# A change to a kernel

A Trainium2 kernel in raw Bass. Each change is traced through the code before it is run; then its result is given, and at the end why.

## The inputs

From the reference program:

~~~python
D_MODEL = 1024
BATCH = 1
SEQ = 256
DEPTH = 2
GRID_W = 64
CTX_LEN = 256
NA_HEAD_DIM = 64
NA_HEADS = (D_MODEL // 2) // NA_HEAD_DIM
NA_WIDTH = NA_HEADS * NA_HEAD_DIM
NA_KH = 8
NA_KW = 16
ML_HEAD_DIM = 128
ML_HEADS = (D_MODEL // 2) // ML_HEAD_DIM
ML_WIDTH = ML_HEADS * ML_HEAD_DIM
ML_CHUNK = 128
ML_GATE_CAP = 15.0
AB_IN_WIDTH = 3 * NA_WIDTH + 4 * ML_WIDTH + 4 * ML_HEADS
RW_HEAD_DIM = 64
RW_HEADS = D_MODEL // RW_HEAD_DIM
RW_DECAY_LORA = 64
RW_AAA_LORA = 64
RW_GATE_LORA = 160
RW_GN_EPS = 64e-5
D_FF = 4 * D_MODEL
ROPE_BASE = 10000.0
NORM_EPS = 1e-6
DEPTH_2 = 1
CHUNK = 64
CONV_K = 4
GDN_HEADS = D_MODEL // 128
GDN_DK = 128
GDN_DV = 128
GDN_QK = GDN_HEADS * GDN_DK
GDN_V = GDN_HEADS * GDN_DV
GDN_CONV_CH = 2 * GDN_QK + GDN_V
SSD_P = 64
SSD_HEADS = D_MODEL // SSD_P
SSD_G = 2
SSD_N = 128
SSD_INNER = SSD_HEADS * SSD_P
SSD_BC = SSD_G * SSD_N
SSD_CONV_CH = SSD_INNER + 2 * SSD_BC
MIX_WIDTH = GDN_V + SSD_INNER
N_EXPERTS = 32
TOP_K = 4
D_FF_2 = D_MODEL
def setup_inputs(seed=0):
    out = dict(first_inputs(seed))
    for name, value in second_inputs(seed + 1).items():
        if name != "x":
            out[name + "_2"] = value
    return out
def setup_inputs(seed=0):
    import zlib
    import numpy as np
    out = dict(_drawn_inputs(seed))
    spreads = {}
    factors = {'na_q_norm': 8.0,
     'na_k_norm': 8.0,
     'na_rpb': 8.0,
     'ml_head_norm': 3.933,
     'rw_w1': 8.0,
     'rw_w2': 8.0,
     'rw_a0': 3.806,
     'rw_lnx_w': 3.173,
     'rw_lnx_b': 6.42,
     'norm2_g_2': 3.041,
     'ssd_d_2': 8.0}
    for name, (base, spread) in spreads.items():
        noise = np.random.default_rng([zlib.crc32(name.encode()), seed]).standard_normal(out[name].shape)
        drawn = base * np.exp(spread * noise) if base else spread * noise
        out[name] = jnp.asarray(drawn.astype(out[name].dtype))
    for name, factor in factors.items():
        out[name] = (out[name] * factor).astype(out[name].dtype)
    return out
~~~

## The kernel

This version passes the check below. Parts that the changes do not touch are left out, as marked.

~~~python
import math
from contextlib import ExitStack
import numpy as np
import concourse.bass as bass
from concourse import mybir
F32 = mybir.dt.float32
U32 = mybir.dt.uint32
I32 = mybir.dt.int32
BF16 = mybir.dt.bfloat16
F32R = mybir.dt.float32r
ALU = mybir.AluOpType
ACT = mybir.ActivationFunctionType
# ... lines 13 to 38 left out
LEVELS = 7
# ... lines 40 to 63 left out
HALF_LEVELS = LEVELS - 1
N_SMALL = C2_LVL + 2 * HALF_LEVELS
def chunk_table():
# ... lines 67 to 69 left out
    for level in range(HALF_LEVELS):
# ... lines 71 to 134 left out
        self.plan, self.after = [], []
# ... lines 136 to 155 left out
    def take(self, pe):
        i = self.used
        pe.wait_ge(self.loaded[i % SLOTS], 16 * (i // SLOTS + 1))
        self.used += 1
        return self.view(i)
# ... lines 161 to 206 left out
    def take(self, pe, k):
        pe.wait_ge(self.s_low, k + 1)
        return self.parts(k)
# ... lines 210 to 229 left out
        banks = ph.ps("bank", [P, 8, 512])
# ... lines 231 to 513 left out
def turn(g, name, jobs, after=None):
# ... lines 515 to 562 left out
        banks = ph.ps("bank", [P, 8, 512])
# ... lines 564 to 770 left out
def attention(g, proj, qT, kT, catT, bm):
# ... lines 772 to 776 left out
    with Phase(g, "attn") as ph:
# ... lines 778 to 781 left out
        S = ph.ps("scores", [P, 3, 2, 512])
# ... lines 783 to 791 left out
        with nc.Block() as block:
            @block.vector
            def _(dve):
                ch = Chain(dve, own)
                v = nc.vector
                def top(u):
# ... lines 798 to 800 left out
                    if q < 2:
                        lat = S[:, u % 3, :, 256:512]
                        ch.link(v.tensor_tensor(lat, lat, bm[:, 2 * p:2 * p + 2, q, :], ALU.add))
# ... lines 804 to 1212 left out
        banks = ph.ps("bank", [P, BANKS, 512])
# ... lines 1214 to 1428 left out
def rw_chunks(g, scr, low_w, low_a, w2, a2, ctab, b16, pick, rows, y, coef, tables, s_stored):
    nc = g.nc
    M8 = KT
    with Phase(g, "rwkv") as ph:
# ... lines 1433 to 1449 left out
        s_sw, s_sa, s_pc, s_ei, s_at, s_ea = n("w"), n("a"), n("chunk_decay"), n("exp_in"), n("cum_before"), n("exp_a")
# ... lines 1451 to 1460 left out
        lat = lambda i: steps[i][1] >= 2
# ... lines 1462 to 1488 left out
        with nc.Block() as block:
            @block.sync
            def _(sync):
                for i, (d, t) in enumerate(steps):
                    if i:
                        sync.wait_ge(s_til, i)
                    for q, name in enumerate(("k", "kk", "r")):
                        if i == 0:
                            continue
                        if name == "r" and not lat(i):
# ... lines 1499 to 1505 left out
                    if i >= 2 and lat(i - 2):
                        sync.wait_ge(s_y0[1], sum(lat(j) for j in range(i - 1)))
# ... lines 1508 to 1512 left out
            def _(pool):
# ... lines 1514 to 1516 left out
                for i, (d, t) in enumerate(steps):
                    masks = [(m, l) for m in (RB, RK) for l in range(2)] if lat(i) else []
                    incl = small(C2_UP if d == 0 else C2_LO)
                    for k in range(1, HALF_LEVELS):
                        for l in range(2):
                            take(s_l[l] if k == 1 else s_t[l])
                            v.tensor_tensor(Lo[l][:, :, :], L[l][:, :, :],
                                            rep(small(C2_LVL + HALF_LEVELS * d + k), M8), ALU.mult).then_inc(s_lo[l], 1)
# ... lines 1525 to 1531 left out
            def _(pe):
# ... lines 1533 to 1567 left out
                def products(i):
                    A, B, K, R = range(4)
                    jobs = ((A, B, 0, s_pl), (K, A, 3, s_pm), (B, R, 1, s_prb), (K, R, 2, s_prk))
                    for lhs, rh, q, s in jobs[:4 if lat(i) else 2]:
# ... lines 1572 to 1577 left out
                def first_level(i, l):
                    take(s_x0[l])
                    take(s_l[l])
                    if lat(i):
# ... lines 1582 to 1602 left out
                def level_yx(k, l):
# ... lines 1604 to 1609 left out
                    if k < HALF_LEVELS - 1:
# ... lines 1611 to 1621 left out
                def solve(i, l):
                    take(s_yc[l])
                    for m in range(M8):
                        for c in range(2):
                            mm = nc.tensor.matmul(banks[l][cs(c), 0, m * CH:m * CH + CH], Y_of(HALF_LEVELS - 1, l, m)[cs(c), :],
                                                  lanes(at[i % 2][:, :])[cs(c), m, l, :], start=True, stop=True)
                    mm.then_inc(s_w[l], 1)
                    take(s_mvc[l])
                    for m in range(M8):
                        for c in range(2):
                            mm = nc.tensor.matmul(banks[l][cs(c), 2, m * CH:m * CH + CH], Y_of(HALF_LEVELS - 1, l, m)[cs(c), :],
                                                  L[l][cs(c), m, :], start=True, stop=True)
                    mm.then_inc(s_u[l], 1)
                def carry(i):
                    b, k, v = (lanes(x) for x in (bt[i % 2][:, :], kt_[i % 2][:, :], vs[i % 2]))
                    w = lanes(at[i % 2][:, :])
                    for l in range(2):
                        take(s_wc[l])
                    for m in range(M8):
                        for c, l in QUADS:
                            mm = nc.tensor.matmul(banks[c][cs(l), 1, m * CH:m * CH + CH], w[cs(c), m, l, :], b[cs(c), m, l, :],
                                                  start=True, stop=True)
                            if m == M8 - 1 and c != l:
                                mm.then_inc(s_pt[c], 1)
                    for m in range(M8):
                        for c, l in QUADS:
                            if m == 0 and c == l:
                                take(s_uc[l])
                            nc.tensor.matmul(banks[c][cs(l), 3, m * CH:m * CH + CH], b[cs(c), m, l, :], L[l][cs(c), m, :],
                                             start=(m == 0), stop=False, skip_group_check=True)
                    for m in range(M8):
                        for c, l in QUADS:
                            mm = nc.tensor.matmul(banks[c][cs(l), 3, m * CH:m * CH + CH], k[cs(c), m, l, :], v[cs(c), m, l, :],
                                                  start=False, stop=True, skip_group_check=True)
                            if m == M8 - 1 and c != l:
                                mm.then_inc(s_g[c], 1)
                def read(i):
                    w, v = lanes(at[i % 2][:, :]), lanes(vs[i % 2])
                    take(s_mask, 4)
                    for m in range(M8):
                        for c, l in QUADS:
                            mm = nc.tensor.matmul(banks[c][cs(l), 0, m * CH:m * CH + CH], w[cs(c), m, l, :], RB[l][cs(c), m, :],
                                                  start=True, stop=True)
                            if m == M8 - 1 and c != l:
                                mm.then_inc(s_qt[c], 1)
                    for l in range(2):
                        for m in range(M8):
                            for c in range(2):
                                nc.tensor.matmul(banks[l][cs(c), 2, m * CH:m * CH + CH], RB[l][cs(c), m, :],
                                                 L[l][cs(c), m, :], start=(m == 0), stop=False, skip_group_check=True)
                        for m in range(M8):
                            for c in range(2):
                                mm = nc.tensor.matmul(banks[l][cs(c), 2, m * CH:m * CH + CH], RK[l][cs(c), m, :],
                                                      v[cs(c), m, l, :], start=False, stop=False, skip_group_check=True)
                        mm.then_inc(s_y0[l], 1)
                def chunk(i, j):
                    c = order(i)[j]
                    s = st[(2 * i + j) % 3]
                    if not (j and last_of_dir(i)):
                        take(s_ptc[c])
                        if j:
                            take(s_s)
                        for m in range(M8):
                            for l in range(2):
                                mm = nc.tensor.matmul(banks[c][cs(l), 1, m * CH:m * CH + CH], X[c][cs(l), m, :], s[cs(l), m, :],
                                                      start=True, stop=True)
                        mm.then_inc(s_ch, 1)
                    else:
                        take(s_ptc[c])
                        take(s_s)
                    if lat(i):
                        take(s_qtc[c])
                        if not j:
                            for l in range(2):
                                take(s_y0[l])
                        for m in range(M8):
                            for l in range(2):
                                mm = nc.tensor.matmul(banks[l][cs(c), 2, m * CH:m * CH + CH], Lo[c][cs(l), m, :], s[cs(l), m, :],
                                                      start=False, stop=True, skip_group_check=True)
                                if j and m == M8 - 1:
                                    mm.then_inc(s_y[l], 1)
                tables["w2"].wait(pe)
                logits(0, 0)
                tables["a2"].wait(pe)
                logits(0, 1)
                tables["masks"].wait(pe)
                totals(0)
                cumulate(0)
                take(s_til)
                nq = 4 if lat(0) else 3
                for q in range(nq):
                    if q >= 2:
                        turned(0, q - 2, q - 1)
                    turn_in(0, q)
                turned(0, nq - 2, nq)
                for i in range(N):
                    nxt = i + 1 < N
                    take(s_s)
                    products(i)
                    first_level(i, 0)
                    first_level(i, 1)
                    for l in range(2):
                        take(s_m[l])
                    if nxt:
                        logits(i + 1, 0)
                    for k in range(1, HALF_LEVELS):
                        level_t(k, 0)
                        level_t(k, 1)
                        if nxt and k == 1:
                            logits(i + 1, 1)
                        if nxt and k == 2:
# ... lines 1733 to 1744 stand in the diff
                    for l in range(2):
                        solve(i, l)
                    carry(i)
                    if lat(i):
                        read(i)
                    chunk(i, 0)
                    for c in range(2):
                        take(s_gc[c])
                    nq = (4 if lat(i + 1) else 3) if nxt else 0
                    if nxt:
                        take(s_til)
                        turn_in(i + 1, 0)
                    chunk(i, 1)
                    for q in range(1, nq):
                        if q >= 2:
                            turned(i + 1, q - 2, q - 1)
                        turn_in(i + 1, q)
                    if nxt:
                        turned(i + 1, nq - 2, nq)
                    if lat(i):
                        for l in range(2):
                            take(s_yo[l])
            @block.scalar
            def _(act):
                take = Take(act)
                exp_of = lambda q: tr[:, q, :, :].rearrange("p a b -> p (a b)")
                def sigmoid(i, which):
                    dst, s, done = ((at, s_wl, s_sw), (bt, s_al, s_sa))[which]
                    for j in range(2):
                        take(s)
                        nc.scalar.activation(dst[i % 2][:, j * 512:j * 512 + 512], banks[j][:, 3, :], ACT.Sigmoid).then_inc(done, 1)
                def decay(i):
                    take(s_tot)
                    nc.scalar.activation(pc[i % 2][:, :, :], banks[0][:, 3, 0:16].rearrange("p (a b) -> p a b", b=2),
                                         ACT.Exp, scale=-DECAY).then_inc(s_pc, 1)
                def exps(i):
                    for j in range(2):
                        take(s_cum)
                        sl = slice(j * 512, j * 512 + 512)
                        nc.scalar.activation(exp_of(1)[:, sl], banks[j][:, 3, :], ACT.Exp, scale=DECAY).then_inc(s_ei, 1)
                        if lat(i):
                            nc.scalar.activation(exp_of(2)[:, sl], banks[j][:, 3, :], ACT.Exp, scale=-DECAY).then_inc(s_ei, 1)
                def exp_a(i):
                    take(s_at)
                    nc.scalar.activation(exp_of(0), at[i % 2][:, :], ACT.Exp, scale=-DECAY).then_inc(s_ea, 1)
                def turned(i, first, last):
                    for q in range(first, last):
                        take(s_tr, 2)
                        nc.scalar.copy(tr[:, q, 4:8, :], banks[1][:, (3, 0)[q % 2], :].rearrange("p (a b) -> p a b", a=4))\
                            .then_inc(s_tra, 1)
                def copy(dst, src, ready, done):
                    take(ready)
                    nc.scalar.copy(dst, heads(src)).then_inc(done, 1)
                for name in ("w2", "a2", "masks"):
                    tables[name].issue(act)
                act.dma_start(ldk[:, K_, :], scr["k"][steps[0][1]]).then_inc(s_ldk, 16)
                act.dma_start(ldk[:, KK_, :], scr["kk"][steps[0][1]]).then_inc(s_ldk, 16)
                tables["ka"].issue(act)
                sigmoid(0, 0)
                act.dma_start(vs[0], scr["v"][steps[0][1]]).then_inc(s_ldv, 16)
                tables["rk"].issue(act)
                sigmoid(0, 1)
                decay(0)
                exps(0)
                exp_a(0)
                turned(0, 0, 4 if lat(0) else 3)
                for i in range(N):
                    nxt = i + 1 < N
                    if lat(i):
                        for l in range(2):
                            copy(RB[l][:, :, :], banks[l][:, 1, :], s_prb[l], s_rb[l])
                            copy(RK[l][:, :, :], banks[l][:, 2, :], s_prk[l], s_rk[l])
                    for l in range(2):
                        take(s_yr[l])
                        nc.scalar.copy(pair(X[l][:, :, :]), x_both(l)).then_inc(s_xc[l], 1)
                    if nxt:
                        sigmoid(i + 1, 0)
                    for k in range(1, HALF_LEVELS):
                        if nxt:
                            if k == 1:
                                sigmoid(i + 1, 1)
                            if k == 2:
# ... lines 1827 to 1833 stand in the diff
                            nc.scalar.copy(pair(Y[l][:, :, :]), banks[l][:, 1:3, 256:512]).then_inc(s_yc[l], 1)
                            if k < HALF_LEVELS - 1:
                                nc.scalar.copy(pair(X[l][:, :, :]), x_both(l)).then_inc(s_xc[l], 1)
                    for l in range(2):
                        copy(L[l][:, :, :], banks[l][:, 3, :], s_mv[l], s_mvc[l])
                    for l in range(2):
                        copy(lanes(at[i % 2][:, :])[:, :, l, :], banks[l][:, 0, :], s_w[l], s_wc[l])
                    for c in range(2):
                        copy(T[c][:, :, :], banks[c][:, 3, :], s_g[c], s_gc[c])
                    if nxt:
                        turned(i + 1, 0, 4 if lat(i + 1) else 3)
            @block.vector
            def _(dve):
                ch, take = Chain(dve, own), Take(dve)
                v = nc.vector
                def mix_k(i):
                    k = kt_[i % 2][:, :]
                    take(s_sa, 2)
                    take(s_ldk, 16 * (3 if lat(i) else 2))
                    if i == 0:
                        tables["ka"].wait(dve)
                        tables["masks"].wait(dve)
                    ch.link(v.scalar_tensor_tensor(out=k, in0=bt[i % 2][:, :], scalar=-1.0, in1=rows["ka"],
                                                   op0=ALU.add, op1=ALU.mult))
                    ch.link(v.scalar_tensor_tensor(out=k, in0=k, scalar=1.0, in1=ldk[:, K_, :],
                                                   op0=ALU.add, op1=ALU.mult))
                def mix_b(i):
                    ch.link(v.tensor_tensor(bt[i % 2][:, :], bt[i % 2][:, :], ldk[:, KK_, :], ALU.mult))
                def bonus_first(i):
                    ch.link(v.tensor_tensor(rt[:, :], ldk[:, R_, :], kt_[i % 2][:, :], ALU.mult))
                def bonus(i):
                    d, t = steps[i]
                    if i == 2:
                        tables["rk"].wait(dve)
                    ch.link(v.tensor_tensor(rt[:, :], rt[:, :], rows["rk"], ALU.mult))
                    ch.link(v.tensor_reduce(coef[:, d, t - 2, :], rt[:, :].rearrange("p (h d) -> p h d", h=RW_H), AX.X, ALU.add))
                def before(i):
                    for j in range(2):
                        take(s_ei, 2 if lat(i) else 1)
                        sl = slice(j * 512, j * 512 + 512)
                        ch.mark(v.tensor_tensor(at[i % 2][:, sl], banks[j][:, 3, :], at[i % 2][:, sl], ALU.subtract))
                    ch.wait()
                    v.sem_inc(s_at, 1)
                def scale(i):
                    e_a, e_i, e_r = (tr[:, q, :, :].rearrange("p a b -> p (a b)") for q in range(3))
                    a, b, k = at[i % 2][:, :], bt[i % 2][:, :], kt_[i % 2][:, :]
                    ch.mark(v.tensor_tensor(b, b, e_i, ALU.mult))
                    ch.mark(v.tensor_tensor(k, k, e_i, ALU.mult))
                    if lat(i):
                        ch.mark(v.tensor_tensor(rt[:, :], ldk[:, R_, :], e_r, ALU.mult))
                    take(s_ea)
                    ch.mark(v.scalar_tensor_tensor(out=a, in0=e_a, scalar=-1.0, in1=ldk[:, KK_, :], op0=ALU.mult, op1=ALU.mult))
                    ch.wait()
                    v.sem_inc(s_til, 1)
                def turned(i, first, last):
                    for q in range(first, last):
                        take(s_tr, 2)
                        v.tensor_copy(tr[:, q, 0:4, :], banks[0][:, (3, 0)[q % 2], :].rearrange("p (a b) -> p a b", a=4))\
                            .then_inc(s_trd, 1)
                def chain(i, j):
                    c = order(i)[j]
                    new = st[(2 * i + j + 1) % 3][:, :, :]
                    take(s_ch)
                    take(s_gc[c])
                    ch.link(v.tensor_tensor(new, heads(banks[c][:, 1, :]), T[c][:, :, :], ALU.add))
                    v.tensor_tensor(new, new, rep(pc[i % 2][:, :, c], CH, 2), ALU.mult).then_inc(s_s, 1)
                mix_k(0)
                mix_b(0)
                before(0)
                scale(0)
                turned(0, 0, 4 if lat(0) else 3)
                for i, (d, t) in enumerate(steps):
                    nxt = i + 1 < N
                    if i % 4 == 0:
                        v.memset(st[(2 * i) % 3][:, :, :], 0.0).then_inc(s_s, 1)
                    strict_lo, strict_up = (C2_LOS, C2_UPS) if d == 0 else (C2_UPS, C2_LOS)
                    level0 = small(C2_LVL + HALF_LEVELS * d)
                    for l in range(2):
                        take(s_pl[l])
                        ch.link(v.tensor_tensor(Lo[l][:, :, :], heads(banks[l][:, 0, :]), rep(level0, M8), ALU.mult))
# ... lines 1914 to 1921 left out
                    for l in range(2):
                        take(s_xc[l])
                        take.n[s_xc[l].name] += HALF_LEVELS - 2
                        v.tensor_copy(pair(Y[l][:, :, :]), banks[l][:, 1:3, 256:512]).then_inc(s_yc[l], 1)
                    for k in range(1, HALF_LEVELS):
# ... lines 1927 to 1931 left out
                        if nxt:
# ... lines 1933 to 1938 left out
                            if k == 4 and lat(i + 1):
                                bonus_first(i + 1)
                    if nxt and lat(i + 1):
# ... lines 1942 to 1951 left out
                    if lat(i):
# ... lines 1953 to 1963 left out
                    if lat(i):
# ... lines 1965 to 1972 left out
                    if nxt:
                        turned(i + 1, 1, 4 if lat(i + 1) else 3)
# ... lines 1975 to 2050 left out
        banks = ph.ps("bank", [P, 5, 512])
# ... lines 2052 to 2230 left out
def gd_chunks(g, feat, ktok, vtok, beta, ga, cums, og, table):
    nc = g.nc
    with Phase(g, "gdn") as ph:
# ... lines 2234 to 2246 left out
        levels = ph.sb("levels", [P, HALF_LEVELS, CH])
        masks = Fetch(g, "ldgdn", [(ident[:, :], table[:, C2_ID * CH:C2_ID * CH + CH]),
                                   (levels[:, :, :].rearrange("p k c -> p (k c)"),
                                    table[:, C2_LVL * CH:(C2_LVL + HALF_LEVELS) * CH])])
# ... lines 2251 to 2270 left out
        with nc.Block() as block:
# ... lines 2272 to 2276 left out
            def _(dve):
# ... lines 2278 to 2339 left out
                for k in range(HALF_LEVELS):
                    for i in range(2):
# ... lines 2342 to 2345 left out
                        else:
                            take(s_xc[i])
                            take.n[s_xc[i].name] += HALF_LEVELS - 1
                            v.tensor_copy(pair(Y[i][:, :, :]), banks[i][:, 0:2, 256:512]).then_inc(s_yc[i], 1)
                for i in range(2):
                    take(s_yc[i], HALF_LEVELS)
# ... lines 2352 to 2381 left out
            def _(pool):
# ... lines 2383 to 2403 left out
                for k in range(1, HALF_LEVELS):
# ... lines 2405 to 2408 left out
            def _(act):
# ... lines 2410 to 2431 left out
                for k in range(1, HALF_LEVELS):
# ... lines 2433 to 2454 left out
            def _(pe):
# ... lines 2456 to 2489 left out
                def level_yx(k, i):
# ... lines 2491 to 2502 left out
                    for m in range(M8):
                        for c in range(2):
                            mm = nc.tensor.matmul(banks[i][other(m, c), 2, m * CH:m * CH + CH], T_of(i, m)[other(m, c), :],
                                                  X[i][other(m, c), m, :], start=False, stop=(k == HALF_LEVELS - 1),
# ... lines 2507 to 2542 left out
                for k in range(1, HALF_LEVELS):
# ... lines 2544 to 2746 left out
        banks = ph.ps("bank", [P, 4, 512])
# ... lines 2748 to 3466 left out
def block2(g, a, out):
    nc = g.nc
    mod = lambda j, t: g.mods[0][:, 8 * j:8 * j + 8, 0]
    with ExitStack() as outer:
# ... lines 3471 to 3522 left out
        S = rounded_alias(nc, acc)
# ... lines 3524 to 3647 left out
~~~

## The check

Each version is built for the chip and then run in the instruction-level simulator with its race detector on. The run must end, and the outputs must be finite and agree with the reference within bounds. A version can fail by a data race, a semaphore race, a deadlock, NaN or inf, wrong values, a read of memory that it has not written, or a refusal by the build. The simulator fills memory that was never written with NaN and refuses most reads of bytes that still belong to an earlier tile. The race detector takes semaphore waits and drains, with what follows from them, as order. Queue order serves between TensorE's matmuls and transposes, except in the row-tile case below; on another engine it does not order a compute instruction's write after an earlier compute instruction's read, whatever the distance. It also counts as data races, when nothing orders them, two engines on one PSUM bank and 32-partition quadrant, reads included; two matmuls from different row tiles of one tiling mode into one bank and quadrant; and two Pool instructions in which different Q7 cores both read or both write the same 16 partitions, the cores being counted from each operand's start partition. A wait on an engine's compute instruction covers its earlier compute instructions. Most reads of SBUF or PSUM bytes last written under another tensor's name are refused, padding included.

## Change 1, to the kernel above

~~~diff
--- before.py
+++ after.py
@@ -1733,12 +1733,13 @@
                             totals(i + 1)
                         if nxt and k == 3:
                             cumulate(i + 1)
-                        if k == HALF_LEVELS - 1:
+                        if k == HALF_LEVELS - 2:
                             take(s_ldv, 16)
                             if nxt:
                                 take(s_at)
                                 take(s_ei, 4 if lat(i + 1) else 2)
                             mask_times_v(i, 0)
+                        if k == HALF_LEVELS - 1:
                             mask_times_v(i, 1)
                         level_yx(k, 0)
                         level_yx(k, 1)
@@ -1827,7 +1828,7 @@
                                 decay(i + 1)
                             if k == 3:
                                 exps(i + 1)
-                            if k == 4:
+                            if k == 5:
                                 exp_a(i + 1)
                         for l in range(2):
                             take(s_yr[l])
~~~

### Trace

1. Hunk 1, PE stream of `rw_chunks`: the `s_ldv`, `s_at` and `s_ei` takes and `mask_times_v(i, 0)` move from `k == HALF_LEVELS - 1` to `k == HALF_LEVELS - 2`; `mask_times_v(i, 1)` stays. Hunk 2, ScalarE stream: `exp_a(i + 1)` moves from k = 4 to k = 5; it touches `s_at`, `at[(i+1)%2]`, `tr[:, 0]` and `s_ea`. No buffer, shape or bank is added.

2. Constants: `LEVELS = 7`, so `HALF_LEVELS = 6` and `range(1, HALF_LEVELS)` gives 1 to 5. Old takes stood at k = 5; new ones stand at k = 4. Both branches run exactly once per step, so the counts per step are unchanged: `s_ldv` +16, `s_at` +1, `s_ei` 4 or 2. At the last step `nxt` is false and only `s_ldv` is taken.

3. Which bank does the early product write? `copy(L[l][:, :, :], banks[l][:, 3, :], s_mv[l], s_mvc[l])` shows that its result is in bank 3 of `banks[l]`; the body itself is left out. Bank 3 also holds the next step's logits, totals and cumulated sums. PE issues `totals(i + 1)` at k = 2 and `cumulate(i + 1)` at k = 3, both before k = 4, so no later gate result lands there.

4. Are the gate readers done with bank 3? ScalarE `exps` reads `banks[j][:, 3, :]` and increments `s_ei` twice per half when latent, so 4 in all, else 2. PE takes exactly 4 or 2. `decay` and both sigmoids precede `exps` on ScalarE and are covered. VectorE `before` reads bank 3 for both halves, then `ch.wait()` and `v.sem_inc(s_at, 1)`. PE takes `s_at` ahead of product 0. The waits moved with the write, so the bank is free.

5. Does waiting earlier on PE make a cycle? At step 0, k = 4, PE has issued `level_t(4, 0)` and `level_t(4, 1)` and waits for `s_at`. That needs VectorE `before(1)`, which needs `exps(1)` from ScalarE k = 3. `exps` stands at the head of that trip and needs `cumulate(1)`, issued at PE k = 3. ScalarE reaches k = 3 after its k = 2 copies, fed by PE `level_yx(2)`. All lie before the wait.

6. Where is `before(i + 1)` on VectorE? Lines 1933 to 1938 are left out. If it stood at k = 5 behind that level's evacuation, PE at k = 4 could never continue. In the old code ScalarE took `s_at` at k = 4 ahead of its `Y` and `X` copies for level 4. A level-5 product built on those copies would then never have been issued, so a VectorE place behind it would have hung the passing version too. `before` at trip 3 or 4 agrees with that; VectorE trip 4 needs only `level_t(4)`, already issued. The dependency of `level_t` on the copies is itself in unseen lines, so some doubt stays.

7. Does the later `exp_a` close a loop through `s_ea`? Only `scale` takes it. ScalarE reaches k = 5 after `s_yr` of level 4, from `level_yx(4)`, which stands behind PE's `s_at` take. `s_at` comes from `before`, and `before` takes only `s_ei`. PE no longer waits on anything that `exp_a` produces. If `scale` follows trip 4's evacuations or later, the chain runs forward: `s_at`, `level_yx(4)`, ScalarE copies, `exp_a`, `s_ea`, `scale`.

8. Data of `exp_a`: it reads `at[(i+1)%2]` and writes `tr[:, 0]`. The next writer of that `at` is `scale`, behind `take(s_ea)`. `before` wrote it ahead of `s_at`. Later writes of `tr[:, 0]` are the `turned` copies, behind `s_tr`, which follows PE's `take(s_til)`, which follows `scale`. The delay leaves each of these ordered.

9. Product 0's other inputs: `take(s_m[l])` for both l precedes the level loop, so the mask product is ready. `s_ldv` is taken before the product. The printed sync guard for older buffers waits on `s_y0[1]` through step i-2, which PE raised long before trip 4 of step i. The load lines are left out.

10. Does early bank-3 data get overwritten or `L` get overwritten early? ScalarE reads it only after its loop, when level 5 has been taken through `s_yr`; level 5 needs Pool's `Lo`, so Pool's last read of `L` is over. `solve` writes banks 0 and 2, and `carry` writes bank 3 only behind `take(s_uc[l])`, whose product reads the copied `L`. Printed `Y` level copies use banks 1 and 2.

11. The riskiest access is `mask_times_v(i, 0)` writing bank 3 one level sooner, closed by `take(s_at)` and `take(s_ei, 4 if lat(i + 1) else 2)` that moved with it. The remaining doubt is a hang over the unseen place of `before` or `scale`. The forecast is a pass.

Verdict before the run: it passes the check (chance of passing: 83 in 100).

### Result

The version failed with a data race.

~~~text
PsumBankConflict: PSUM bank conflict (core 0): PE WRITE(rwkv_psum_lane0) and the earlier DVE READ(rwkv_psum_lane0) both use PSUM bank 3, partitions 0-31, and nothing orders them: the earlier instruction is DVE instruction #986 and engine PE is only synchronized with DVE instructions through #985.
Prior Instruction I-17123 : DVE TensorTensor wait:S[rwkv_exp_in]>=3 out=[dt.float32@rwkv_A1_set:[[1024, 128], [1, 512]]] in=[dt.float32@rwkv_psum_lane0_set+1536:[[2048, 128], [1, 512]], dt.float32@rwkv_A1_set:[[1024, 128], [1, 512]]] op=AluOpType.subtract  update:S[rwkv_v_chain]++1
Current Instruction I-9056 :  PE Matmult wait:S[rwkv_exp_in]>=2 out=[dt.float32@rwkv_psum_lane0_set+1536:[[2048, 64], [1, 64]]] in=[dt.float32@x_set:[[4096, 64], [1, 64]], dt.float32@rwkv_mat_KA0_set:[[512, 64], [1, 64]]] start_tensor_calc=True stop_tensor_calc=True tile_size=(64, 64) tile_position=(0, 0) 
~~~

## Trying a fix

The message sets PE's write of bank 3, waiting for `rwkv_exp_in` >= 2, against VectorE's read in `before(1)`, waiting for >= 3; PE is ordered only through VectorE #985. Steps 0 and 1 evidently are not latent: `exps(0)` already raises `s_ei` to 2 and `before(0)` raises `s_at` to 1. PE's prologue takes neither, so its takes at step 0 are met by step 0's own gate work; every later step lags likewise. At k = 5 other waits likely supplied the order; moving the takes and `mask_times_v(i, 0)` to k = 4 exposed the lag. PE must count the prologue's increments. Taking both after the first `s_til` makes the loop's waits 2 and 4, and mends every step without undoing the move.

~~~diff
--- before.py
+++ after.py
@@ -1709,4 +1709,6 @@
                 cumulate(0)
                 take(s_til)
+                take(s_at)
+                take(s_ei, 4 if lat(0) else 2)
                 nq = 4 if lat(0) else 3
                 for q in range(nq):
~~~

At step 0 the loop's takes now ask for `s_at` >= 2 and `s_ei` >= 4, so both halves of `before(1)` and `exps(1)` precede product 0. The prologue takes follow `s_til`, behind those increments, and cannot stall. The tighter wait could hang if `before` needed later PE work, but #985 directly ahead of it is already complete and `cumulate(1)` is issued at k = 3. Unseen loads or the place of `scale` leave some risk; a pass is likely. Chance of passing: 88 in 100.

The patched version passed the check.

The run confirms the running-total cause, and the patch cures the fault with both hunks kept, though neither was run alone and no chip was used. What it gives up is PE going ahead of `before(i + 1)` at k = 4. "Every later step lags likewise" is too strong: before a latent step `s_ei` was only 2 of 4 short, while `s_at` lagged a whole step. The try's "other waits" at k = 5 is a guess at left-out lines.

## Why change 1 failed

The check's rule decides: PE and VectorE on one bank and quadrant need an order. The old order likely came through ScalarE: `exp_a(i + 1)`, counted correctly, took `s_at` before the level-4 copies, and `level_t(5, ...)` likely takes those. The Trainium skill's PSUM page names the overlap `PSUM_COLLISION`, with colliding reads mostly wrong; a matmul landing first also destroys the sums. A chip is exposed.

The trace in hindsight. Step 4 went wrong: "PE takes exactly 4 or 2" and "so the bank is free" compared increments per step, never running totals. Step 2 likewise settled for unchanged counts per step. The line `take.n[s_xc[l].name] += HALF_LEVELS - 2` shows that takes are cumulative, and the printed prologue, from `cumulate(0)` to `take(s_til)`, has no take of either semaphore.

Step 5's claim that PE's `s_at` wait at k = 4 needs `before(1)` is false for the changed version, and so are step 7's chain through `s_at` from the `before` of the next step to `level_yx(4)` and step 11's "closed by". Step 6 saw ScalarE take `s_at` ahead of its level-4 copies but used that only to look for a hang; it was likely part of the order being removed. Its "could never continue" is false too, since the `s_at` wait at step i was met by `before(i)`. Through `s_at`, these links hold only in the patched version. Step 7 also says that PE no longer waits on anything `exp_a` produces, yet `take(s_til)` follows `scale`, which takes `s_ea`.

To carry over. When a guarded access moves earlier, or another engine's wait moves later, total each semaphore from the prologue on to see which step's increment meets the wait. If it is an earlier step's, find the indirect chain that really protected the access and check that the change keeps it, or correct the count.
